# A change to a kernel

A Trainium2 kernel in raw Bass. Each change is traced through the code before it is run; then its result is given, and at the end why.

## The inputs

From the reference program:

~~~python
D_MODEL = 1024
BATCH = 1
SEQ = 256
DEPTH = 2
DEC_BATCH = 8
DEC_SEQ = 1
PAST_LEN = 2048
PAGE_SIZE = 128
POOL_WIDTH = D_MODEL // 2
POOL_WINDOWS = (2, 4, 8, 16)
POOL_GROUPS = len(POOL_WINDOWS)
POOL_GROUP_DIM = POOL_WIDTH // POOL_GROUPS
POOL_BUF = max(POOL_WINDOWS) - 1
RET_HEADS = 8
RET_HEAD_DIM = 64
RET_WIDTH = RET_HEADS * RET_HEAD_DIM
RET_CHUNK = 128
ROPE_THETA = 10000.0
MIX_WIDTH = POOL_WIDTH + RET_WIDTH
IN_WIDTH = POOL_WIDTH + 4 * RET_WIDTH
D_FF = 2816
N_EXPERTS = 8
TOP_K = 2
D_FF_EXPERT = 1408
N_DENSE = (DEPTH + 1) // 2
N_MOE = DEPTH // 2
PLE_DIM = 256
NORM_EPS = 1e-6
kernel_name = "hymba_pool_retention_moe_step"
_drawn_inputs = setup_inputs
def setup_inputs(seed: int = 0) -> dict:
    key = jax.random.key(seed)
    ks = jax.random.split(key, 24)
    f32 = jnp.float32
    nrm = lambda k, s, sc: jax.random.normal(k, s, f32) * sc
    return {
        "x_prompt": nrm(ks[0], (BATCH, SEQ, D_MODEL), 1.0),
        "x_sample": nrm(ks[1], (DEC_BATCH, DEC_SEQ, D_MODEL), 1.0),
        "state_pool": nrm(ks[2], (DEPTH, DEC_BATCH, POOL_BUF, POOL_WIDTH), 1.0),
        "state_ret": nrm(ks[3], (DEPTH, DEC_BATCH, RET_HEADS, RET_HEAD_DIM, RET_HEAD_DIM), 0.5),
        "p_prompt": nrm(ks[4], (DEPTH, BATCH, SEQ, PLE_DIM), 1.0),
        "p_sample": nrm(ks[5], (DEPTH, DEC_BATCH, DEC_SEQ, PLE_DIM), 1.0),
        "norm1": 1.0 + nrm(ks[6], (DEPTH, D_MODEL), 0.05),
        "w_in": nrm(ks[7], (DEPTH, D_MODEL, IN_WIDTH), D_MODEL ** -0.5),
        "w_pool": nrm(ks[8], (DEPTH, POOL_GROUPS, POOL_GROUP_DIM, POOL_GROUP_DIM), POOL_GROUP_DIM ** -0.5),
        "pool_scale": 1.0 + nrm(ks[9], (DEPTH, POOL_WIDTH), 0.1),
        "w_o": nrm(ks[10], (DEPTH, MIX_WIDTH, D_MODEL), MIX_WIDTH ** -0.5),
        "norm2": 1.0 + nrm(ks[11], (DEPTH, D_MODEL), 0.05),
        "ffn_w_gate": nrm(ks[12], (N_DENSE, D_MODEL, D_FF), D_MODEL ** -0.5),
        "ffn_w_up": nrm(ks[13], (N_DENSE, D_MODEL, D_FF), D_MODEL ** -0.5),
        "ffn_w_down": nrm(ks[14], (N_DENSE, D_FF, D_MODEL), D_FF ** -0.5),
        "moe_router": nrm(ks[15], (N_MOE, D_MODEL, N_EXPERTS), D_MODEL ** -0.5),
        "moe_w_gate": nrm(ks[16], (N_MOE, N_EXPERTS, D_MODEL, D_FF_EXPERT), D_MODEL ** -0.5),
        "moe_w_up": nrm(ks[17], (N_MOE, N_EXPERTS, D_MODEL, D_FF_EXPERT), D_MODEL ** -0.5),
        "moe_w_down": nrm(ks[18], (N_MOE, N_EXPERTS, D_FF_EXPERT, D_MODEL), D_FF_EXPERT ** -0.5),
        "w_ple": nrm(ks[19], (DEPTH, PLE_DIM, D_MODEL), PLE_DIM ** -0.5),
        "w_ple_gate": nrm(ks[20], (DEPTH, D_MODEL, D_MODEL), D_MODEL ** -0.5),
        "final_norm": 1.0 + nrm(ks[21], (D_MODEL,), 0.05),
    }
def setup_inputs(seed=0):
    import zlib
    import numpy as np
    out = dict(_drawn_inputs(seed))
    spreads = {}
    factors = {}
    for name, (base, spread) in spreads.items():
        noise = np.random.default_rng([zlib.crc32(name.encode()), seed]).standard_normal(out[name].shape)
        drawn = base * np.exp(spread * noise) if base else spread * noise
        out[name] = __import__('jax').numpy.asarray(drawn.astype(out[name].dtype))
    for name, factor in factors.items():
        out[name] = (out[name] * factor).astype(out[name].dtype)
    return out
~~~

## The kernel

This version passes the check below. Parts that the changes do not touch are left out, as marked.

~~~python
from contextlib import ExitStack
import numpy as np
import concourse.bass as bass
from concourse import mybir
F32 = mybir.dt.float32
F32R = mybir.dt.float32r
I32 = mybir.dt.int32
ALU = mybir.AluOpType
ACT = mybir.ActivationFunctionType
AX_X = mybir.AxisListType.X
P = 128
D = 1024
DC = D // P
NP = 256
NS = 8
T = NP + NS
DEPTH = 2
POOL_W = 512
PC = POOL_W // P
WINDOWS = (2, 4, 8, 16)
BUF = 15
HEADS, HD = 8, 64
RC = 512 // P
IN_W = POOL_W + 4 * 512
FF = 2816
NE = 8
FE = 1408
# ... lines 28 to 31 left out
CH = 128
STEPS = ((0, 512), (512, 512), (1024, 384))
PAD = 16
RAW = 4
SPL = 4
UNIT = 2048
# ... lines 38 to 50 stand in the diff
    def put(name, v):
        a, n = CONST[name]
        c[:v.shape[0], a:a + n] = v.reshape(v.shape[0], n)
    p = np.arange(P)
    put("ident", np.eye(P, dtype=f))
    rot = np.zeros((P, P), f)
    for m in range(P):
        if m % HD < HD // 2:
            rot[m + HD // 2, m] = -1.0
        else:
            rot[m - HD // 2, m] = 1.0
# ... lines 62 to 67 stand in the diff
    pos = np.concatenate([np.arange(NP), np.full(NS, PAST)]).astype(f)
    ang = (pos[None, :] * inv[p % half][:, None]).astype(f)
    put("cos", np.cos(ang).astype(f))
# ... lines 71 to 78 left out
    own = 2 * np.arange(RC)[None, :] + (p[:, None] // HD)
# ... lines 80 to 93 left out
    valid = np.ones((P, 3), f)
# ... lines 95 to 99 left out
def sample_rows():
    z = np.zeros((64, NS, P), np.float32)
    for b in range(NS):
# ... lines 103 to 108 stand in the diff
PLEU = [("w_ple", 0, 2, 0, D)] + [("w_ple_gate", 0, DC, 256 * j, 256) for j in range(4)]
EC = FE // P
GROUPS = (EC + 1) // 2
# ... lines 112 to 123 left out
PART, PART_CHUNKS, PART_FULL = part_units()
PART_UNITS = len(PART)
# ... lines 126 to 130 left out
U_MIX, A_MIX, F_MIX = [0], [0], [0]
U_WO, U_FF, U_PLE, A_WO, A_FF, A_PLE, F_FF = [], [], [], [], [], [], []
# ... lines 133 to 164 left out
PARTS_AT = {0: 0, 1: 8, 2: 16, 3: 24, 5: 32}
SQUARES_AT = {0: 0, 1: 8, 3: 16, 4: 24, 6: 32}
# ... lines 167 to 177 stand in the diff
for _l in range(DEPTH):
    for _group in AFTER + [LAST[_l]]:
# ... lines 180 to 186 left out
    for s, (lo, n) in enumerate(STEPS):
        for half in range(2):
# ... lines 189 to 218 left out
TMP_TAIL = TMP_EXP1 + (NE - 2) // 2 * (TMP_ODD + TMP_EVEN) + tmp_steps("last", True)
# ... lines 220 to 248 left out
    def step(self, ev):
        return self.k_at + self.tmp[ev], self.k + self.tmp[ev]
# ... lines 251 to 256 left out
def program(nc, t):
    with ExitStack() as ctx:
        at = [16512]
        def place(name, shape, dt=F32, offset=None):
            n = 4 * int(np.prod(shape[1:]))
            if offset is None:
                offset = at[0]
                at[0] += (n + 31) // 32 * 32
            return nc.alloc_sbuf_tensor_at(name, list(shape), dt, offset=offset)
        def sem(name):
            return ctx.enter_context(nc.semaphore(name))
        const = place("const", [P, NCONST])
        raw = [place(f"raw{i}", [P, UNIT]) for i in range(RAW)]
        whi = [place(f"whi{i}", [P, UNIT], F32R) for i in range(SPL)]
        wlo = [place(f"wlo{i}", [P, UNIT], F32R) for i in range(SPL)]
        h = place("h", [P, DC, T])
        x_at, ple_at = at[0], at[0] + 8 * DC * T
        xh = place("xh", [P, DC, T], F32R)
        xl = place("xl", [P, DC, T], F32R)
        ph = place("ph", [P, 2, T], F32R)
        pl = place("pl", [P, 2, T], F32R)
        selb = place("selb", [64, NS, P], F32, ple_at)
        gains = place("gains", [P, 5, DC])
# ... lines 280 to 288 stand in the diff
        wsum_at = at[0]
        wsum = place("wsum", [P, PC, PAD + T])
# ... lines 291 to 295 left out
        S = place("S", [P, NS, RC, HD])
        kv_at = at[0]
        kv = place("kv", [P, 2, 2, RC, HD])
# ... lines 299 to 307 left out
        mh = place("mh", [P, DC, T], F32R)
        ml = place("ml", [P, DC, T], F32R)
        assert at[0] <= 229344, at[0]
        kz = place("kz", [P, 2, 512], F32, mix_at)
        vpad = place("vpad", [P, 2, RC, 3, HD], F32, mix_at + 4096)
        sc = place("sc", [P, 2, RC, CH], F32, mix_at + 4096 + 6144)
        qxi = place("qxi", [P, RC, CH], F32, mix_at + 4096 + 6144 + 4096)
# ... lines 315 to 321 stand in the diff
        hv = place("hv", [P, 2, T], F32, mix_at + 8 * T)
        esb = place("esb", [P, DC, T], F32, arena)
# ... lines 324 to 358 left out
        xn = place("xn", [P, DC, T], F32, x_at)
        xeh = place("xeh", [P, DC, 2, P], F32R, x_at + 4 * DC * T)
        BLK = ((0, P), (1, P), (2, NS))
# ... lines 362 to 368 stand in the diff
        part_hi, part_lo, sq_ready, ss_added = sem("part_hi"), sem("part_lo"), sem("sq_ready"), sem("ss_added")
        std_ready = sem("std_ready")
        zeroed, cosed, roped, silu_g = sem("zeroed"), sem("cosed"), sem("roped"), sem("silu_g")
        s_decayed, s_ready, qm_ready = sem("s_decayed"), sem("s_ready"), sem("qm_ready")
# ... lines 373 to 379 stand in the diff
        dm_ready, sig_ready, routed, gate_hi, gate_lo = (sem("dm_ready"), sem("sig_ready"), sem("routed"),
                                                         sem("gate_hi"), sem("gate_lo"))
        xt_hi, y_ready = sem("xt_hi"), sem("y_ready")
# ... lines 383 to 389 left out
        def C(name, rows=P):
            a, n = CONST[name]
            return const[0:rows, a:a + n]
        ident, rot, mean = C("ident"), C("rot"), C("mean")
# ... lines 394 to 396 left out
        def chunk_full(eng, n):
            by_unit, count = CHUNK_FULL[n]
# ... lines 399 to 405 stand in the diff
                    return
                first = {1: A_WO[0], 2: A_PLE[0] - DC, 3: A_PLE[0] + DC, 4: A_WO[1],
                         6: A_PLE[1] + DC}[stage]
                eng.wait_ge(acc_free, first + m + 1)
        part_cols = [(DC if kind != "down" else EC) * w * P for kind, _, w, _, _ in PART]
        cols = {}
# ... lines 412 to 433 left out
        def _(sp):
# ... lines 435 to 439 left out
            def dense(layer, first, specs):
                for j, (name, k0, n, c0, w) in enumerate(specs):
                    u = first + j
                    m = t[name][layer]
                    load(u % RAW, u - RAW + 1 if u >= RAW else None, m[k0 * P:(k0 + n) * P, c0:c0 + w], n, w)
# ... lines 445 to 453 left out
            def experts(turn):
                for pos in sorted(turn.units):
                    name, back, k0, n, c0, w, _ = turn.units[pos]
                    off, u = turn.unit(pos)
# ... lines 458 to 469 stand in the diff
            dense(1, U_MIX[1], W_IN)
            dense(1, U_WO[1], W_O)
# ... lines 472 to 496 left out
        def _(pe):
            def weights_first(out, w_hi, w_lo, x_hi, x_lo, start, stop):
                pe.matmul(out, w_hi, x_hi, start=start, stop=False)
                pe.matmul(out, w_hi, x_lo, start=False, stop=False)
                return pe.matmul(out, w_lo, x_hi, start=False, stop=stop)
            def chunk(at, n, u, k, w, m, xhi, xlo, row_ready=None):
                if at >= 4:
                    pe.wait_ge(acc_free, n - 3)
                out = bank[at % 4][:, 0:T]
                H = whi[u % SPL][:, 0:k * w].rearrange("p (k w) -> p k w", k=k)
# ... lines 507 to 541 stand in the diff
                    blk = int(name[2])
# ... lines 543 to 563 left out
                elif name in ("S1", "S2"):
                    blk = int(name == "S2")
                    pe.wait_ge(side_free, SIDE[l, "vt1"] + 1)
                    for c in range(RC):
                        mm = pe.matmul(b[:, c * P:(c + 1) * P], kz[:, blk, c * P:(c + 1) * P],
                                       vpad[:, blk, c, 0:3:2, :], start=True, stop=True)
                elif name in ("o0", "o1"):
                    blk = int(name[1])
                    pe.wait_ge(side_free, SIDE[l, f"sc{blk}1"] + 1)
                    pe.wait_ge(zeroed, 5 * (l + 1))
                    if blk:
                        pe.wait_ge(side_free, SIDE[l, "S1"] + 1)
                        pe.wait_ge(qxi_ready, l + 1)
# ... lines 577 to 596 left out
                elif name == "tail":
                    pe.wait_ge(acc_free, A_MIX[l] + 16)
                    for g in range(PC):
                        mm = pe.transpose(b[0:BUF + NS, g * P:(g + 1) * P], upad[:, g, PAD + NP - BUF:PAD + T], ident)
                elif name[:2] == "wp":
                    g = int(name[2])
                    pe.wait_ge(d_ready, PC * l + g + 1)
                    mm = pe.matmul(b[:, 0:T], wpool[:, g, :], wsum[:, g, PAD:PAD + T], start=True, stop=True)
# ... lines 605 to 613 stand in the diff
                        for c in range(DC):
                            mm = pe.matmul(b[0:w, j * NE:(j + 1) * NE], xn[:, c, j * P:j * P + w], wr[:, c, :],
# ... lines 616 to 647 left out
            def run_turn(turn):
                e = turn.e
                for pos in turn.places():
# ... lines 651 to 656 left out
                    if pos in turn.units and name != "moe_w_down":
# ... lines 658 to 662 left out
                        for kc in range(n):
                            X, Y = xeh[:, k0 + kc, turn.slot, :], xel[:, k0 + kc, turn.slot, :]
# ... lines 665 to 668 left out
                    elif pos in turn.units:
# ... lines 670 to 673 left out
                        for i2 in range(n):
                            f = k0 + i2
                            X, Y = hh[:, f - 4 * s, :], hl[:, f - 4 * s, :]
# ... lines 677 to 713 left out
            def over_expert(e):
# ... lines 715 to 719 left out
                for i in range(EC + DC):
                    pe.wait_ge(o_landed[0], e * (16 * (EC + DC)) + 16 * (i + 1))
                    pe.wait_ge(o_done, e * OVER_DVE + (i + 2))
                    if i < EC:
                        pe.wait_ge(o_landed[1], e * (16 * EC) + 16 * (i + 1))
                        for a in range(2):
                            for k in range(DC):
                                mm = pe.matmul(bank[a][:, 0:T], owt[:, a, k * P:(k + 1) * P], xn[:, k, :],
                                               start=(k == 0), stop=(k == DC - 1))
                    else:
                        for k in range(EC):
# ... lines 731 to 754 stand in the diff
                    pe.wait_ge(side_free, SIDE_MOE)
# ... lines 756 to 767 left out
                    with pe.If(pe.value_load(flag[0:1, 0:1], min_val=0, max_val=2 * T) > 0):
                        with pe.Fori(0, NE) as e:
                            over_expert(e)
                        pe.wait_ge(o_done, NE * OVER_DVE)
                u = U_PLE[l]
                pe.wait_ge(lo_ready, u + 1)
# ... lines 774 to 782 stand in the diff
            def hi(off, n, pair=0):
                act.wait_ge(raw_landed[off % RAW], pair * (16 * 2 * MOE_EACH // RAW) + 16 * (off // RAW + 1))
                if off >= SPL:
                    act.wait_ge(unit_used, pair * (2 * MOE_EACH) + (off - (SPL - 1)))
                act.activation(whi[off % SPL][:, 0:n], raw[off % RAW][:, 0:n], ACT.Copy).then_inc(hi_ready, 1)
# ... lines 788 to 813 stand in the diff
                                act.activation(tg[:, m, :], tg[:, m, :], ACT.Silu).then_inc(silu_f, 1)
                            elif kind == "up":
                                act.wait_ge(acc_free, n.chunk + (a + m + 1))
# ... lines 817 to 821 left out
            def run_turn(turn):
                e = turn.e
                for pos in turn.places():
# ... lines 825 to 834 left out
                    for ev in turn.events.get(pos, []):
# ... lines 836 to 841 left out
                        elif kind == "y":
                            off, u = turn.unit(pos)
                            act.wait_ge(unit_used, u + 1)
                            for half in range(2):
                                act.activation(yh[:, half * 512:(half + 1) * 512], bank[4 + half][:, :], ACT.Copy,
                                               scale=gslot[:, 0:1]).then_inc(y_hi, 1)
                        elif kind == "x":
# ... lines 849 to 861 stand in the diff
                    if j == 0:
                        norm(l, "norm1")
# ... lines 864 to 867 left out
                for g in range(PC):
                    i = SIDE[l, f"wp{g}"]
                    act.wait_ge(side_full, i + 1)
                    act.activation(mh[:, g, :], bank[4 + i % 4][:, 0:T], ACT.Copy,
                                   scale=pscale[:, l, g:g + 1]).then_inc(mix_hi, 1)
# ... lines 873 to 887 stand in the diff
                               ACT.Copy).then_inc(ple_hi, 1)
                for j in range(4):
# ... lines 890 to 896 stand in the diff
                    act.activation(w1[:, :], dm[:, :], ACT.Sigmoid)
                    act.activation(w2[:, :], dm[:, :], ACT.Sigmoid, scale=-1.0).then_inc(sig_ready, 1)
                    act.activation(identr[:, :], ident, ACT.Copy).then_inc(identr_ready, 1)
# ... lines 900 to 942 left out
        def _(dve):
            steps = 0
            def step(ins):
                nonlocal steps
                steps += 1
                ins.then_inc(dve_step, 1)
                dve.wait_ge(dve_step, steps)
            def lo(off, n, u=None):
                u = off if u is None else u
                dve.wait_ge(hi_ready, u + 1)
                dve.tensor_tensor(wlo[off % SPL][:, 0:n], raw[off % RAW][:, 0:n],
                                  whi[off % SPL][:, 0:n].bitcast(F32), ALU.subtract).then_inc(lo_ready, 1)
# ... lines 955 to 957 left out
            def finish(stage, m):
                n = PARTS_AT[stage] + m
                dve.wait_ge(part_hi, n + 1)
                if stage in GAIN:
                    dve.scalar_tensor_tensor(out=xl[:, m, :], in0=h[:, m, :], scalar=gains[:, GAIN[stage], m:m + 1],
                                             in1=xh[:, m, :].bitcast(F32), op0=ALU.mult,
                                             op1=ALU.subtract).then_inc(part_lo, 1)
                else:
                    dve.tensor_tensor(ml[:, m, :], h[:, m, :], mh[:, m, :].bitcast(F32), ALU.subtract).then_inc(part_lo, 1)
            def feed_forward():
                for half in range(2):
# ... lines 969 to 975 stand in the diff
                            else:
                                dve.wait_ge(unit_used, n.unit + (i + 1))
# ... lines 978 to 990 left out
            def side(l, name):
                i = SIDE[l, name]
                dve.wait_ge(side_full, i + 1)
                return bank[4 + i % 4]
# ... lines 995 to 1002 stand in the diff
                if name[:2] in ("rq", "rk"):
# ... lines 1004 to 1045 left out
                elif name[:2] == "bc":
# ... lines 1047 to 1050 left out
                    last = dve.tensor_tensor(kv[:, i % 2, :, :, :],
                                             b[:, :].rearrange("p (s c e) -> p s c e", s=2, c=RC),
                                             k.unsqueeze(3).to_broadcast([P, 2, RC, HD]), ALU.mult)
                elif name == "qS":
                    src = b[0:HD, 0:2 * NS * RC].rearrange("p (s c a) -> p a c s", s=NS, c=RC)
# ... lines 1056 to 1061 stand in the diff
                    dve.wait_ge(mix_hi, 8 * l + g + 1)
                    last = dve.scalar_tensor_tensor(out=ml[:, g, :], in0=b[:, 0:T], scalar=pscale[:, l, g:g + 1],
                                                    in1=mh[:, g, :].bitcast(F32), op0=ALU.mult, op1=ALU.subtract)
                elif name[:2] == "mu":
                    c = int(name[2])
# ... lines 1067 to 1079 stand in the diff
                last.then_inc(side_free, 1)
            def mix_part(l, c):
                dve.wait_ge(mix_hi, 8 * l + PC + c + 1)
                dve.tensor_tensor(ml[:, PC + c, :], og[:, c, :], mh[:, PC + c, :].bitcast(F32),
                                  ALU.subtract).then_inc(mix_lo, 1)
            def z_chunk(l, c):
                n = A_MIX[l] + c
# ... lines 1087 to 1094 stand in the diff
                early = C("early").rearrange("p (g n) -> p g n", g=PC)[:, g, :]
                step(dve.tensor_tensor(wsum[:, g, PAD:2 * PAD], wsum[:, g, PAD:2 * PAD], early, ALU.mult))
# ... lines 1097 to 1208 left out
            def over_expert(e):
# ... lines 1210 to 1212 left out
                for i in range(EC):
                    dve.wait_ge(o_silu, e * EC + (i + 1))
                    dve.tensor_tensor(ohid[:, i, :], osg[:, :], bank[1][:, 0:T], ALU.mult).then_inc(o_done, 1)
                for m in range(DC):
                    dve.wait_ge(o_used, e * OVER_PE + (EC + m + 2))
# ... lines 1218 to 1230 stand in the diff
                    if j == 0:
                        side_step(l, "norm1")
                    for c in (2 * j, 2 * j + 1):
                        z_chunk(l, c)
# ... lines 1235 to 1240 stand in the diff
                        side_step(l, name)
                    if j == 6:
                        dve.tensor_tensor(qxi[:, :, :], qk[:, 0, :, CH:2 * CH], xi, ALU.mult).then_inc(qxi_ready, 1)
# ... lines 1244 to 1248 left out
                for j in range(4):
                    ahead(U_WO[l] + j)
                    for m in (2 * j, 2 * j + 1):
                        add_h(A_WO[l] + m, m)
# ... lines 1253 to 1262 stand in the diff
                                                 in1=rstd[:, :], op0=ALU.mult, op1=ALU.mult).then_inc(xn_ready, 1)
                    route()
# ... lines 1265 to 1296 left out
        def _(pool):
            steps = 0
            def step(ins):
                nonlocal steps
                steps += 1
                ins.then_inc(pool_step, 1)
                pool.wait_ge(pool_step, steps)
# ... lines 1304 to 1321 left out
            for l in range(DEPTH):
# ... lines 1323 to 1331 left out
                pool.memset(sbd[:, :, :], 0.0).then_inc(zeroed, 1)
                pool.memset(vpad[:, :, :, 1, :], 0.0).then_inc(zeroed, 1)
# ... lines 1334 to 1339 stand in the diff
                for a, name in enumerate(("rq", "rk")):
                    for c in range(RC):
# ... lines 1342 to 1345 left out
                pool.wait_ge(cosed, 8 * (l + 1))
                for a in range(2):
# ... lines 1348 to 1353 stand in the diff
                for g in range(PC):
                    src, width = upad[:, g, :], 1
                    to_tmp = g % 2 == 1
                    while width < WINDOWS[g]:
                        dst = wtmp if to_tmp else wsum[:, g, :]
                        a = 2 * width - 1
                        ins = pool.tensor_tensor(dst[:, a:PAD + NP], src[:, a:PAD + NP], src[:, a - width:PAD + NP - width],
                                                 ALU.add)
                        width *= 2
                        if width == WINDOWS[g]:
                            ins.then_inc(wsummed, 1)
                            pool.wait_ge(wsummed, PC * l + g + 1)
# ... lines 1366 to 1376 stand in the diff
                pool.dma_start(t["new_ret_sample"][l].rearrange("s (c a) d e -> (a d) s c e", a=2), S[:, :, :, :]).then_inc(state_out, 16)
                pool.wait_ge(side_free, SIDE[l, "tail"] + 1)
# ... lines 1379 to 1405 left out
def kernel(**inputs):
# ... lines 1407 to 1414 left out
    arrays = {
        "x": columns(a["x_prompt"], a["x_sample"], D),
        "p": np.ascontiguousarray(np.stack([columns(a["p_prompt"][l], a["p_sample"][l], PLE) for l in range(DEPTH)], 1)),
        "gains": by_partition(np.concatenate([a["norm1"], a["norm2"], a["final_norm"][None]])),
# ... lines 1419 to 1424 stand in the diff
        arrays[name] = np.ascontiguousarray(a[name])
    nc = bacc.Bacc("TRN2", target_bir_lowering=False, num_devices=1)
# ... lines 1427 to 1433 left out
~~~

## The check

Each version is built for the chip and then run in the instruction-level simulator with its race detector on. The run must end, and the outputs must be finite and agree with the reference within bounds. A version can fail by a data race, a semaphore race, a deadlock, NaN or inf, wrong values, a read of memory that it has not written, or a refusal by the build. The simulator fills memory that was never written with NaN and refuses most reads of bytes that still belong to an earlier tile.

## Change 1, to the kernel above

~~~diff
--- before.py
+++ after.py
@@ -38,13 +38,14 @@
 AHEAD = 2
 CONST = {}
 _at = 0
-for _name, _n in (("ident", P), ("rot", P), ("mean", P), ("hmean", P), ("upper", P),
+for _name, _n in (("mean", P), ("eps", 1), ("ident", P), ("rot", P), ("hmean", P), ("upper", P),
                   ("cos", T), ("sin", T), ("decay", 2 * RC * CH), ("xi", RC * CH), ("zeta", HEADS),
                   ("gchunk", RC), ("gamma", RC), ("early", PC * PAD), ("wsel", PC * NS),
-                  ("iota", P), ("tie", NE), ("valid", 3), ("eps", 1)):
+                  ("iota", P), ("tie", NE), ("valid", 3), ("hvar", RC * HEADS)):
     CONST[_name] = (_at, _n)
     _at += _n
 NCONST = _at
+FIRST_CONST = P + 1
 def constants():
     f = np.float32
     c = np.zeros((P, NCONST), f)
@@ -62,6 +63,8 @@
     put("rot", rot)
     put("mean", np.full((P, P), 1.0 / D, f))
     put("hmean", np.where(p[:, None] // HD == p[None, :] // HD, f(1.0 / HD), f(0)))
+    heads = 2 * np.arange(RC)[None, :, None] + p[:, None, None] // HD
+    put("hvar", np.where(heads == np.arange(HEADS)[None, None, :], f(1.0 / HD), f(0)))
     put("upper", np.where(p[:, None] < p[None, :], f(1), f(0)))
     half = HD // 2
     inv = f(10000.0) ** (-np.arange(half, dtype=f) / f(half))
@@ -103,6 +106,9 @@
         z[b, b, 0:HD] = 1
         z[32 + b, b, HD:P] = 1
     return z
+def head_rows():
+    h = np.arange(HEADS)[:, None, None]
+    return (h == 2 * np.arange(RC)[None, :, None] + np.arange(P)[None, None, :] // HD).astype(np.float32)
 Z_ORDER = ((512, "q"), (1024, "k"), (1536, "v"), (0, "u"), (2048, "g"))
 W_IN = [("w_in", 0, DC, at + 256 * j, 256) for at, _ in Z_ORDER for j in range(2)]
 W_O = [("w_o", 0, DC, 256 * j, 256) for j in range(4)]
@@ -167,11 +173,12 @@
 GAIN = {0: 0, 1: 2, 3: 1}
 NORM_STAGE = {(0, "norm1"): 0, (0, "norm2"): 1, (1, "norm1"): 3, (1, "norm2"): 4, (2, "norm1"): 6}
 NORM_ORDER = {k: i for i, k in enumerate(NORM_STAGE)}
-AFTER = [["norm1"], [], [f"rq{c}" for c in range(RC)], [], [f"rk{c}" for c in range(RC)], [],
-         ["kt0", "kt1", "vt0", "vt1"], ["vs", "sc00", "sc01", "o0", "win"],
-         ["sc10", "sc11", "S1", "S2", "bc0", "bc1"],
-         ["bc2", "bc3", "o1", "qS", "tail", "wp0", "wp1", "wp2", "wp3"],
-         [f"mu{c}" for c in range(RC)] + [f"va{c}" for c in range(RC)]]
+AFTER = [["norm1"], [], [f"rq{c}" for c in range(RC)], [], [f"rk{c}" for c in range(RC)],
+         ["kt0", "kt1", "sc00", "sc01"],
+         ["vt0", "vt1", "vs", "o0"], ["sc10", "sc11", "bc0", "bc1", "bc2", "bc3"],
+         ["S1", "S2", "win", "tail", "o1"],
+         ["qS", "wp0", "wp1", "wp2", "wp3"] + [f"mu{c}" for c in range(RC)],
+         ["va"] + [f"rb{c}" for c in range(RC)]]
 LAST = (["norm2"], ["norm2", "lg"] + [f"tr{i}" for i in range(6)] + ["pos", "over"])
 SIDE = {}
 _at = 0
@@ -280,9 +287,8 @@
         pscale = place("pscale", [P, DEPTH, PC])
         ssum = place("ssum", [P, T])
         sq = place("sq", [P, 2, T])
-        std = place("std", [P, T])
         rstd = place("rstd", [P, T])
-        rstd8 = place("rstd8", [P, T])
+        hrow = place("hrow", [HEADS, RC, P])
         wr = place("wr", [P, DC, NE])
         arena = at[0]
         qk = place("qk", [P, 2, RC, T])
@@ -315,7 +321,7 @@
         oc = place("oc", [P, RC, T], F32, x_at)
         osq = place("osq", [P, RC, T], F32, x_at + 4 * RC * T)
         og = place("og", [P, RC, T], F32, x_at + 8 * RC * T)
-        stdv = place("stdv", [P, 2, T], F32, x_at + 12 * RC * T)
+        rvar = place("rvar", [HEADS, T], F32, x_at + 12 * RC * T)
         fh = place("fh", [P, EC, T], F32R, arena)
         fl = place("fl", [P, EC, T], F32R, arena + 4 * EC * T)
         tg = place("tg", [P, 2, T], F32, mix_at)
@@ -362,7 +368,7 @@
         bank = [ctx.enter_context(nc.psum_tensor(f"bank{i}", [P, 512], F32)) for i in range(8)]
         raw_landed = [sem(f"raw_landed{i}") for i in range(RAW)]
         hi_ready, lo_ready, unit_used = sem("hi_ready"), sem("lo_ready"), sem("unit_used")
-        base_in, layer_in = sem("base_in"), sem("layer_in")
+        x_in, first_in, const_in, layer_in = sem("x_in"), sem("first_in"), sem("const_in"), sem("layer_in")
         pool_kept, state_out, y_out = sem("pool_kept"), sem("state_out"), sem("y_out")
         acc_full, acc_free = sem("acc_full"), sem("acc_free")
         side_full, side_free = sem("side_full"), sem("side_free")
@@ -373,7 +379,7 @@
         qxi_ready, wsummed, d_ready = sem("qxi_ready"), sem("wsummed"), sem("d_ready")
         osq_ready, og_ready, stdv_ready = sem("osq_ready"), sem("og_ready"), sem("stdv_ready")
         s2_ready = sem("s2_ready")
-        on_ready, mix_hi, mix_lo = sem("on_ready"), sem("mix_hi"), sem("mix_lo")
+        mix_hi, mix_lo = sem("mix_hi"), sem("mix_lo")
         silu_f, scaled_f, f_hi, f_lo = sem("silu_f"), sem("scaled_f"), sem("f_hi"), sem("f_lo")
         ple_hi, ple_lo, gate_ready, ge_ready = sem("ple_hi"), sem("ple_lo"), sem("gate_ready"), sem("ge_ready")
         identr_ready, moe_zeroed, xn_ready = sem("identr_ready"), sem("moe_zeroed"), sem("xn_ready")
@@ -399,7 +405,7 @@
             eng.wait_ge(unit_used if by_unit else acc_full, count)
         def h_final(eng, stage, m):
             if stage == 0:
-                eng.wait_ge(base_in, 80)
+                eng.wait_ge(x_in, 48)
             else:
                 if stage == 5:
                     eng.wait_ge(tmp_free, TMP_TAIL + 2 + m)
@@ -458,12 +464,16 @@
                     e = turn.e - (back + (turn.kind == "tail"))
                     m = t[name][0][e] if isinstance(e, int) else t[name][0][bass.ds(e, 1)].rearrange("a k w -> (a k) w")
                     load(off % RAW, u - (RAW - 1), m[k0 * P:(k0 + n) * P, c0:c0 + w], n, w)
-            sp.dma_start(h[:, :, :], t["x"]).then_inc(base_in, 16)
-            sp.dma_start(gains[:, :, :], t["gains"]).then_inc(base_in, 16)
-            sp.dma_start(const[:, :], t["const"]).then_inc(base_in, 16)
-            sp.dma_start(pscale[:, :, :], t["pscale"]).then_inc(base_in, 16)
-            sp.dma_start(wr[:, :, :], t["moe_router"][0].rearrange("(c p) e -> p c e", p=P)).then_inc(base_in, 16)
-            dense(0, U_MIX[0], W_IN)
+            sp.dma_start(h[:, 0:4, :], t["x"][:, 0:4, :]).then_inc(x_in, 16)
+            sp.dma_start(gains[:, :, :], t["gains"]).then_inc(x_in, 16)
+            sp.dma_start(h[:, 4:8, :], t["x"][:, 4:8, :]).then_inc(x_in, 16)
+            sp.dma_start(const[:, 0:FIRST_CONST], t["const"][:, 0:FIRST_CONST]).then_inc(first_in, 16)
+            dense(0, U_MIX[0], W_IN[:2])
+            sp.dma_start(const[:, FIRST_CONST:], t["const"][:, FIRST_CONST:]).then_inc(const_in, 16)
+            sp.dma_start(pscale[:, :, :], t["pscale"]).then_inc(const_in, 16)
+            sp.dma_start(wr[:, :, :], t["moe_router"][0].rearrange("(c p) e -> p c e", p=P)).then_inc(const_in, 16)
+            sp.dma_start(hrow[:, :, :], t["hrow"]).then_inc(const_in, 16)
+            dense(0, U_MIX[0] + 2, W_IN[2:])
             dense(0, U_WO[0], W_O)
             feed_forward()
             dense(0, U_PLE[0], PLEU)
@@ -507,35 +517,41 @@
                 L = wlo[u % SPL][:, 0:k * w].rearrange("p (k w) -> p k w", k=k)
                 for kc in range(k):
                     if row_ready is not None:
-                        pe.wait_ge(f_lo, row_ready + (kc + 1))
+                        ready, before = row_ready
+                        pe.wait_ge(ready, before + (kc + 1))
                     mm = weights_first(out, H[:, kc, m * P:(m + 1) * P], L[:, kc, m * P:(m + 1) * P],
                                        xhi[:, kc, :], xlo[:, kc, :], kc == 0, kc == k - 1)
                 return mm
-            def unit_pair(u, n, xhi, xlo):
+            def unit_pair(u, n, xhi, xlo, row_ready=None):
                 pe.wait_ge(lo_ready, u + 1)
-                chunk(n, n, u, DC, 256, 0, xhi, xlo).then_inc(acc_full, 1)
+                chunk(n, n, u, DC, 256, 0, xhi, xlo, row_ready).then_inc(acc_full, 1)
                 chunk(n + 1, n + 1, u, DC, 256, 1, xhi, xlo).then_inc(unit_used, 1)
             def feed_forward():
                 for half in range(2):
                     n = Count(half)
                     for i, (kind, _, w, a, _) in enumerate(PART):
                         pe.wait_ge(lo_ready, n.unit + (i + 1))
+                        row_ready = (f_lo, n.hidden) if i == 2 * GROUPS else (part_lo, PARTS_AT[1]) if i + half == 0 else None
                         for m in range(w):
                             down = kind == "down"
                             mm = chunk(n.chunk + a + m, n.chunk + (a + m), n.unit + i, EC if down else DC, w * P, m,
                                        fh if down else xh, fl if down else xl,
-                                       n.hidden if i == 2 * GROUPS else None)
+                                       row_ready if m == 0 else None)
                             mm.then_inc(acc_full if m < w - 1 else unit_used, 1)
+                        if i + half == 0:
+                            side_step(0, "norm2")
             def side_step(l, name):
                 i = SIDE[l, name]
                 if i >= 4:
                     pe.wait_ge(side_free, i - 3)
                 b = bank[4 + i % 4]
                 if name in ("norm1", "norm2"):
+                    pe.wait_ge(first_in, 16)
                     pe.wait_ge(ss_added, SQUARES_AT[NORM_STAGE[l, name]] + DC)
                     mm = pe.matmul(b[:, 0:T], mean, ssum[:, :], start=True, stop=True)
                 elif name[:2] in ("rq", "rk"):
                     a, c = int(name[1] == "k"), int(name[2])
+                    pe.wait_ge(const_in, 64)
                     pe.wait_ge(acc_free, A_MIX[l] + 4 * a + c + 1)
                     mm = pe.matmul(b[:, 0:T], rot, qk[:, a, c, :], start=True, stop=True)
                 elif name[:2] in ("kt", "vt"):
@@ -605,9 +621,14 @@
                 elif name[:2] == "mu":
                     pe.wait_ge(side_free, SIDE[l, "qS"] + 1)
                     mm = pe.matmul(b[:, 0:T], C("hmean"), o[:, int(name[2]), :], start=True, stop=True)
-                elif name[:2] == "va":
-                    pe.wait_ge(osq_ready, RC * l + int(name[2]) + 1)
-                    mm = pe.matmul(b[:, 0:T], C("hmean"), osq[:, int(name[2]), :], start=True, stop=True)
+                elif name == "va":
+                    hvar = C("hvar").rearrange("p (c e) -> p c e", c=RC)
+                    for c in range(RC):
+                        pe.wait_ge(osq_ready, RC * l + c + 1)
+                        mm = pe.matmul(b[0:HEADS, 0:T], hvar[:, c, :], osq[:, c, :], start=(c == 0), stop=(c == RC - 1))
+                elif name[:2] == "rb":
+                    pe.wait_ge(side_free, SIDE[l, "va"] + 1)
+                    mm = pe.matmul(b[:, 0:T], hrow[:, int(name[2]), :], rvar[:, :], start=True, stop=True)
                 elif name == "lg":
                     pe.wait_ge(xn_ready, DC)
                     for j, w in BLK:
@@ -731,24 +752,38 @@
                             mm = pe.matmul(bank[0][:, 0:T], owt[:, 0, k * P:(k + 1) * P], ohid[:, k, :],
                                            start=(k == 0), stop=(k == EC - 1))
                     mm.then_inc(o_used, 1)
-            pe.wait_ge(base_in, 80)
             for l in range(DEPTH):
                 for j in range(10):
-                    if j == 0:
-                        pe.wait_ge(part_lo, PARTS_AT[3 * l] + DC)
-                    unit_pair(U_MIX[l] + j, A_MIX[l] + 2 * j, xh, xl)
+                    unit_pair(U_MIX[l] + j, A_MIX[l] + 2 * j, xh, xl, (part_lo, PARTS_AT[3 * l]) if j == 0 else None)
                     for name in AFTER[j]:
                         side_step(l, name)
                 for name in AFTER[10]:
                     side_step(l, name)
                 pe.wait_ge(side_free, SIDE[l, "wp3"] + 1)
-                pe.wait_ge(mix_lo, RC * (l + 1))
-                for j in range(4):
+                for first_row in (0, PC):
+                    for m in range(4):
+                        u, n = U_WO[l] + m // 2, A_WO[l] + m
+                        H = whi[u % SPL][:, :].rearrange("p (k w) -> p k w", k=DC)
+                        L = wlo[u % SPL][:, :].rearrange("p (k w) -> p k w", k=DC)
+                        own = slice(m % 2 * P, (m % 2 + 1) * P)
+                        pe.wait_ge(lo_ready, u + 1)
+                        if first_row == 0:
+                            pe.wait_ge(acc_free, n - 3)
+                        for k in range(first_row, first_row + PC):
+                            if k >= PC and m == 0:
+                                pe.wait_ge(mix_lo, RC * l + k - PC + 1)
+                            mm = weights_first(bank[n % 4][:, 0:T], H[:, k, own], L[:, k, own], mh[:, k, :], ml[:, k, :],
+                                               k == 0, k == DC - 1)
+                        if first_row:
+                            mm.then_inc(acc_full if m % 2 == 0 else unit_used, 1)
+                for j in range(2, 4):
                     unit_pair(U_WO[l] + j, A_WO[l] + 2 * j, mh, ml)
+                if l:
+                    for name in LAST[1]:
+                        side_step(1, name)
                 for name in LAST[l]:
                     side_step(l, name)
                 if l == 0:
-                    pe.wait_ge(part_lo, PARTS_AT[1] + DC)
                     feed_forward()
                 else:
                     pe.wait_ge(acc_free, A_FF[1])
@@ -774,9 +809,8 @@
                 pe.wait_ge(ple_lo, l + 1)
                 for m in range(DC):
                     chunk(A_PLE[l] + m, A_PLE[l] + m, u, 2, D, m, ph, pl).then_inc(acc_full if m < DC - 1 else unit_used, 1)
-                pe.wait_ge(part_lo, PARTS_AT[5 if l else 2] + DC)
                 for j in range(4):
-                    unit_pair(U_PLE[l] + 1 + j, A_PLE[l] + 8 + 2 * j, mh, ml)
+                    unit_pair(U_PLE[l] + 1 + j, A_PLE[l] + 8 + 2 * j, mh, ml, (part_lo, PARTS_AT[5 if l else 2]) if j == 0 else None)
             side_step(DEPTH, "norm1")
         @block.scalar
         def _(act):
@@ -788,26 +822,33 @@
             def ahead(u):
                 if u + AHEAD < N_UNITS:
                     hi(u + AHEAD, cols[u + AHEAD])
+            def part(stage, m):
+                dst = xh if stage in GAIN else mh
+                scale = gains[:, GAIN[stage], m:m + 1] if stage in GAIN else 1.0
+                act.activation(dst[:, m, :], h[:, m, :], ACT.Copy, scale=scale).then_inc(part_hi, 1)
+            def square(stage, m):
+                n = SQUARES_AT[stage] + m
+                if n >= 2:
+                    act.wait_ge(ss_added, n - 1)
+                act.activation(sq[:, n % 2, :], h[:, m, :], ACT.Square).then_inc(sq_ready, 1)
             def finish(stage, m):
                 h_final(act, stage, m)
                 if stage in PARTS_AT:
-                    dst = xh if stage in GAIN else mh
-                    scale = gains[:, GAIN[stage], m:m + 1] if stage in GAIN else 1.0
-                    act.activation(dst[:, m, :], h[:, m, :], ACT.Copy, scale=scale).then_inc(part_hi, 1)
+                    part(stage, m)
                 if stage in SQUARES_AT:
-                    n = SQUARES_AT[stage] + m
-                    if n >= 2:
-                        act.wait_ge(ss_added, n - 1)
-                    act.activation(sq[:, n % 2, :], h[:, m, :], ACT.Square).then_inc(sq_ready, 1)
+                    square(stage, m)
             def norm(l, name):
+                act.wait_ge(first_in, 16)
                 act.wait_ge(side_full, SIDE[l, name] + 1)
                 i = SIDE[l, name] % 4
-                act.activation(std[:, :], bank[4 + i][:, 0:T], ACT.Sqrt, bias=C("eps")).then_inc(std_ready, 1)
+                act.activation(rstd[:, :], bank[4 + i][:, 0:T], ACT.Sqrt, bias=C("eps")).then_inc(std_ready, 1)
             def feed_forward():
                 for half in range(2):
                     n = Count(half)
                     for i, (kind, c, w, a, _) in enumerate(PART):
                         hi(n.unit + i + AHEAD, part_cols[(i + AHEAD) % PART_UNITS])
+                        if i + half == 0:
+                            norm(0, "norm2")
                         for m in range(w):
                             if kind == "gate":
                                 act.wait_ge(acc_free, n.chunk + (a + m + 1))
@@ -849,13 +890,13 @@
                             b = wait_step(turn, ev)
                             act.activation(xeh[:, 2 * i:2 * i + 2, :, :].rearrange("p c a s -> p (c a s)"), b[:, :],
                                            ACT.Copy).then_inc(xe_hi, 1)
-            act.wait_ge(base_in, 80)
+            h_final(act, 0, 0)
             for m in range(DC):
-                finish(0, m)
-                if m == 1:
-                    hi(0, cols[0])
-                if m == 4:
-                    hi(1, cols[1])
+                part(0, m)
+            hi(0, cols[0])
+            for m in range(DC):
+                square(0, m)
+            hi(1, cols[1])
             for l in range(DEPTH):
                 for j in range(10):
                     ahead(U_MIX[l] + j)
@@ -873,15 +914,11 @@
                 for c in range(RC):
                     act.wait_ge(side_free, SIDE[l, f"mu{c}"] + 1)
                     act.activation(osq[:, c, :], oc[:, c, :], ACT.Square).then_inc(osq_ready, 1)
+                i = SIDE[l, "va"]
+                act.wait_ge(side_full, i + 1)
+                act.activation(rvar[:, :], bank[4 + i % 4][0:HEADS, 0:T], ACT.Sqrt, bias=C("eps", HEADS)).then_inc(stdv_ready, 1)
                 for c in range(RC):
-                    i = SIDE[l, f"va{c}"]
-                    act.wait_ge(side_full, i + 1)
-                    if c >= 2:
-                        act.wait_ge(on_ready, RC * l + c - 1)
-                    act.activation(stdv[:, c % 2, :], bank[4 + i % 4][:, 0:T], ACT.Sqrt,
-                                   bias=C("eps")).then_inc(stdv_ready, 1)
-                for c in range(RC):
-                    act.wait_ge(on_ready, RC * l + c + 1)
+                    act.wait_ge(side_free, SIDE[l, f"rb{c}"] + 1)
                     act.activation(mh[:, PC + c, :], og[:, c, :], ACT.Copy).then_inc(mix_hi, 1)
                 act.wait_ge(side_free, SIDE[l, "bc3"] + 1)
                 act.activation(ph[:, :, :].rearrange("p a n -> p (a n)"), pin[:, :, :].rearrange("p a n -> p (a n)"),
@@ -890,7 +927,8 @@
                     ahead(U_WO[l] + j)
                     for m in (2 * j, 2 * j + 1):
                         finish(4 if l else 1, m)
-                norm(l, "norm2")
+                if l:
+                    norm(1, "norm2")
                 act.wait_ge(state_out, 64 * (l + 1))
                 if l:
                     act.wait_ge(dm_ready, 1)
@@ -969,7 +1007,9 @@
                     n = Count(half)
                     for i, (kind, c, w, a, full) in enumerate(PART):
                         j = i + AHEAD
-                        lo(n.unit + j, part_cols[j % PART_UNITS], n.unit + j)
+                        lo(n.unit + j, part_cols[j % PART_UNITS])
+                        if i + half == 0:
+                            side_step(0, "norm2")
                         for m in range(w):
                             if m < w - 1:
                                 dve.wait_ge(acc_full, n.full + (full + 1))
@@ -995,8 +1035,7 @@
             def side_step(l, name):
                 if name in ("norm1", "norm2"):
                     dve.wait_ge(std_ready, NORM_ORDER[l, name] + 1)
-                    step(dve.reciprocal(rstd[:, :], std[:, :]))
-                    dve.tensor_scalar(rstd8[:, :], rstd[:, :], float(HD) ** -0.5, None, ALU.mult).then_inc(side_free, 1)
+                    dve.reciprocal(rstd[:, :], rstd[:, :]).then_inc(side_free, 1)
                     dve.wait_ge(side_free, SIDE[l, name] + 1)
                     return
                 b = side(l, name)
@@ -1056,6 +1095,7 @@
                     dve.tensor_copy(o[0:HD, :, NP:T], src[:, 0, :, :])
                     last = dve.tensor_copy(o[HD:P, :, NP:T], src[:, 1, :, :])
                 elif name == "tail":
+                    dve.wait_ge(s_ready, 4 * (l + 1))
                     last = dve.tensor_copy(utail[:, :], b[0:BUF + NS, :])
                 elif name[:2] == "wp":
                     g = int(name[2])
@@ -1067,13 +1107,13 @@
                     if c == 0:
                         dve.wait_ge(side_free, SIDE[l, "qS"] + 1)
                     last = dve.tensor_tensor(oc[:, c, :], o[:, c, :], b[:, 0:T], ALU.subtract)
-                elif name[:2] == "va":
+                elif name == "va":
+                    dve.wait_ge(stdv_ready, l + 1)
+                    last = dve.reciprocal(rvar[:, :], rvar[:, :])
+                elif name[:2] == "rb":
                     c = int(name[2])
-                    dve.wait_ge(stdv_ready, RC * l + c + 1)
-                    dve.reciprocal(stdv[:, c % 2, :], stdv[:, c % 2, :]).then_inc(side_free, 1)
-                    dve.wait_ge(side_free, SIDE[l, name] + 1)
                     dve.wait_ge(og_ready, RC * l + c + 1)
-                    dve.tensor_tensor(og[:, c, :], og[:, c, :], stdv[:, c % 2, :], ALU.mult).then_inc(on_ready, 1)
+                    dve.tensor_tensor(og[:, c, :], og[:, c, :], b[:, 0:T], ALU.mult).then_inc(side_free, 1)
                     if c:
                         mix_part(l, c - 1)
                     return
@@ -1087,8 +1127,11 @@
                 chunk_full(dve, n)
                 part, i = divmod(c, 4)
                 dst = (qk[:, 0, i, :], qk[:, 1, i, :], v[:, i, :], upad[:, i, PAD:PAD + T], sg[:, i, :])[part]
-                scale = rstd8 if part == 1 else rstd
-                dve.tensor_tensor(dst, bank[n % 4][:, 0:T], scale[:, :], ALU.mult).then_inc(acc_free, 1)
+                if part == 1:
+                    dve.scalar_tensor_tensor(out=dst, in0=bank[n % 4][:, 0:T], scalar=float(HD) ** -0.5, in1=rstd[:, :],
+                                             op0=ALU.mult, op1=ALU.mult).then_inc(acc_free, 1)
+                else:
+                    dve.tensor_tensor(dst, bank[n % 4][:, 0:T], rstd[:, :], ALU.mult).then_inc(acc_free, 1)
             def pool_diff(l, g):
                 dve.wait_ge(wsummed, PC * l + g + 1)
                 dve.wait_ge(side_free, SIDE[l, "win"] + 1)
@@ -1218,13 +1261,10 @@
                     dve.tensor_tensor(osg[:, :], bank[0][:, 0:T], orow[:, :], ALU.mult).then_inc(o_scaled, 1)
                     dve.wait_ge(o_scaled, e * DC + (m + 1))
                     dve.tensor_tensor(h[:, m, :], h[:, m, :], osg[:, :], ALU.add).then_inc(o_done, 1)
-            dve.wait_ge(base_in, 80)
             for m in range(DC):
                 finish(0, m)
-                if m == 1:
-                    lo(0, cols[0])
-                if m == 4:
-                    lo(1, cols[1])
+            lo(0, cols[0])
+            lo(1, cols[1])
             for l in range(DEPTH):
                 for j in range(10):
                     ahead(U_MIX[l] + j)
@@ -1235,6 +1275,8 @@
                     for name in AFTER[j]:
                         if name == "norm1":
                             continue
+                        if name in ("rq0", "wp0"):
+                            dve.wait_ge(const_in, 64)
                         if name == "wp0":
                             for g in range(PC):
                                 pool_diff(l, g)
@@ -1253,10 +1295,10 @@
                     if l == 0:
                         for m in (2 * j, 2 * j + 1):
                             finish(1, m)
-                side_step(l, "norm2")
                 if l == 0:
                     feed_forward()
                 else:
+                    side_step(1, "norm2")
                     dve.wait_ge(state_out, 128)
                     for m in range(DC):
                         dve.scalar_tensor_tensor(out=xn[:, m, :], in0=h[:, m, :], scalar=gains[:, 3, m:m + 1],
@@ -1334,6 +1376,7 @@
                 pool.memset(vs2[:, :, :], 0.0).then_inc(zeroed, 1)
                 pool.memset(qm[:, :, :, :], 0.0).then_inc(zeroed, 1)
                 pool.wait_ge(layer_in, 80 * (l + 1))
+                pool.wait_ge(const_in, 64)
                 pool.tensor_tensor(S[:, :, :, :].rearrange("p s c e -> p s c e"), S[:, :, :, :],
                                    C("gamma").unsqueeze(1).unsqueeze(3).to_broadcast([P, NS, RC, HD]),
                                    ALU.mult).then_inc(s_decayed, 1)
@@ -1348,6 +1391,11 @@
                     rows = slice(a * HD, (a + 1) * HD)
                     pool.tensor_copy(qm[rows, :, :, a], qk[rows, 0, :, NP:T].rearrange("p c s -> p s c")).then_inc(qm_ready, 1)
                     pool.wait_ge(qm_ready, 2 * l + a + 1)
+                pool.wait_ge(s_decayed, l + 1)
+                for i in range(4):
+                    pool.wait_ge(side_free, SIDE[l, f"bc{i}"] + 1)
+                    pool.tensor_tensor(S[:, 2 * i:2 * i + 2, :, :], S[:, 2 * i:2 * i + 2, :, :], kv[:, i % 2, :, :, :],
+                                       ALU.add).then_inc(s_ready, 1)
                 pool.wait_ge(side_full, SIDE[l, "vs"] + 1)
                 wtmp = sq[:, :, :].rearrange("p a n -> p (a n)")
                 pool.wait_ge(acc_free, A_MIX[l] + 16)
@@ -1366,11 +1414,6 @@
                         else:
                             step(ins)
                         src, to_tmp = dst, not to_tmp
-                pool.wait_ge(s_decayed, l + 1)
-                for i in range(4):
-                    pool.wait_ge(side_free, SIDE[l, f"bc{i}"] + 1)
-                    pool.tensor_tensor(S[:, 2 * i:2 * i + 2, :, :], S[:, 2 * i:2 * i + 2, :, :], kv[:, i % 2, :, :, :],
-                                       ALU.add).then_inc(s_ready, 1)
                 pool.wait_ge(side_free, SIDE[l, "S2"] + 1)
                 pool.dma_start(t["new_ret_prompt"][l, 0].rearrange("(c a) d e -> (a d) c e", a=2), s2[:, :, :]).then_inc(state_out, 16)
                 pool.wait_ge(s_ready, 4 * (l + 1))
@@ -1419,6 +1462,7 @@
         "pscale": by_partition(a["pool_scale"]),
         "const": constants(),
         "selb": sample_rows(),
+        "hrow": head_rows(),
     }
     for name in ("state_pool", "state_ret", "w_in", "w_pool", "w_o", "ffn_w_gate", "ffn_w_up", "ffn_w_down",
                  "moe_router", "moe_w_gate", "moe_w_up", "moe_w_down", "w_ple", "w_ple_gate"):
~~~

### Trace

1. Hunks in order.
- Constants are reordered (`mean`, `eps` first, `hvar` added, `FIRST_CONST = 129`) and `head_rows` is new.
- `AFTER` moves side steps, which renumbers `SIDE` and with it banks 4 to 7. `va0..3` become `va`, `rb0..3`.
- `std`, `rstd8` and `stdv` go; `hrow` and `rvar` come.
- `base_in` splits into `x_in`, `first_in`, `const_in`; `on_ready` goes.
- SP splits the loads of `h` and `const`.
- PE: `row_ready` becomes a (semaphore, count) pair. `feed_forward` gains `side_step(0, "norm2")`. `va`/`rb` matmuls are new, the first two `W_O` units are split in row halves, and a block `if l: for name in LAST[1]` is added.
- ACT: `part`/`square` split, the Sqrt goes into `rstd`, `norm(0, "norm2")` moves into `feed_forward`, and `rvar` gets its Sqrt.
- DVE: in-place reciprocals, `rb` multiplies, norm2 moved, key scale folded in.
- Pool: the `S` additions move ahead of the window sums.
- Host: the `hrow` array is added.

2. Constants and loads. `mean` takes columns 0..127 and `eps` column 128, so `const[:, 0:129]` holds both. `norm` on ACT and PE waits `first_in` 16, one DMA. `x_in` 48 is three DMAs of 16 and `const_in` 64 is four. Each wait asks for the full total, so a partial count of one DMA cannot satisfy it. DVE `finish(0, m)` reads `h` and `gains` after `part_hi`, which follows ACT's `h_final(act, 0, 0)` wait for 48. This closes.

3. Who reads `const` early? ACT's `bias=C("eps")` is covered by `first_in`. DVE waits `const_in` at `rq0`, Pool before `gamma`, and PE at `rq`/`rk`, before the first use of `ident` at `kt0`. `hrow` rides on `const_in` too, before `rb`. Covered.

4. New operands. `rvar[:, :]` spans 8 partitions at `x_at + 12*RC*T`. It is written from `bank[..][0:HEADS, 0:T]` with `C("eps", HEADS)`, the same 8 partitions. The `rb` matmul contracts K=8, `hrow` [8,128] with `rvar` [8,264], giving 264 fp32 columns inside one bank. `hvar` [128,8] against `osq` gives 8 output rows. Legal. The DVE `rb` multiply has one PSUM input. The in-place reciprocal of `rvar` follows `stdv_ready`, and `rb` waits `side_free, SIDE[l, "va"] + 1`. Ordered.

5. `W_O` split. For m = 0..3, n = A_WO..A_WO+3 take four distinct banks. The group starts at k == 0 and stops at k == 7 in each, so interleaving keeps one open group per bank. The `acc_free, n - 3` wait is made in the first half. Increments come only in the second half: `acc_full`, `unit_used`, `acc_full`, `unit_used`, the old order. Units U_WO and U_WO+1 are converted by the calls `ahead(U_MIX[l] + 8)` and `+ 9`, so no cycle arises. Rows 4..7 wait `mix_lo` RC*l + 1 to RC*l + 4 on m == 0, and later m follow on the same queue. Sound.

6. Reordered side steps. Does each PE step still wait for the DVE result it consumes? `o0` waits `side_free, SIDE[l, f"sc{blk}1"] + 1`. Before the change the order was `vt0, vt1, vs, sc00, sc01, o0`, so that count covered the DVE step of `vt0`. Now it is `sc00, sc01, vt0, vt1, vs, o0`. With i = SIDE of `o0`, `vt0` is i-3, so its completion needs `side_free` >= i-2. The general wait is `side_free, i - 3` and the `sc01` wait is also (i-4)+1 = i-3. Both stop at `sc01`. The `zeroed` wait concerns Pool memsets. If `o0` reads `vpad[:, 0]`, as its pairing with `sc` suggests, nothing printed orders that read after DVE's `vt0` write. The operand lines of `o0` and the body of `vs` are left out, so a wait there could still close this. It remains a strong suspicion.

7. `S1` waits `side_free` for `vt1` + 1, which includes the `kt` steps. `o1` waits `sc11` and `S1`, both later than `vt1`. These hold.

8. Pool's moved `S` additions: `bc0..bc3` are now in group 7 and `tail` in group 8. DVE's `tail` waits `s_ready` 4(l+1). Pool reaches the additions after the `qm` copies and needs only `bc` frees, each of which DVE issues before `tail`. Bank pacing for PE is at most four steps. `kv[:, i % 2]` reuse has its lines left out in DVE. No cycle is visible.

9. PE norm2 calls. After the change PE has, for l = 0, first the retained loop:
`for name in LAST[l]: side_step(l, name)`
with `LAST[0] = ["norm2"]`, and then `feed_forward`, whose first unit ends in
`if i + half == 0: side_step(0, "norm2")`.
So PE issues `side_step(0, "norm2")` twice. ACT calls `norm(0, "norm2")` once and DVE performs its step once. For l = 1 the added `if l` block and the retained loop likewise run the whole `LAST[1]` list twice.

10. Following layer 0, let i = SIDE[0, "norm2"]. The first matmul waits `side_free` i-3 and `ss_added` SQUARES_AT[1] + 8 = 16, and writes `bank[4 + i % 4]`. `side_full` becomes i+1 (the common increment is in left-out lines, but every consumer waits i+1). ACT, past `hi(...)`, passes `side_full, i + 1` and reads that bank for its Sqrt. The second matmul waits the same `side_free` i-3, `first_in` 16 and `ss_added` 16, all already met, and writes the same bank columns 0..263.

11. Does anything between the two calls make PE wait for ACT's Sqrt? Unit 0 of `feed_forward` waits `lo_ready`, whose unit is converted during the `W_O` loop. It also waits `part_lo` up to 8+8, posted in `finish(1, m)`, and `acc_free` counts freed by `add_h`. All of these precede `norm` on ACT and the reciprocal on DVE. So ACT's PSUM read and PE's second write are unordered. Per the Trainium skill's PSUM page, two engines on one bank and quadrant at once is a collision, and the hardware does not arbitrate.

12. Consequence after that: `side_full` runs one ahead, so ACT's `norm(1, "norm1")` wait for i+2 is met by the duplicate, before the real norm1 matmul. That gives a further unordered pair. All increments come from PE in order, so this shows as unordered data, not as competing increments. `side_free` still advances once per consumer, and PE only waits on it for earlier steps, so no deadlock comes first.

13. Ranking. The possible `vt0`/`o0` race comes earliest and is a data race. The doubled norm2 step is certain from printed lines and is also a data race on a PSUM bank. Wrong values could follow, but the race detector is expected to stop the run first. The forecast is a data race.

Verdict before the run: it fails with a data race (chance of passing: 3 in 100).

### Result

The version failed with a data race.

~~~text
RaceCondition: Single-core race (core 0)
WRITE(vpad_95) without proper synchronization with prior op READ(vpad_95) which is PE instruction #374, but this WRITE is only synchronized with PE instructions through #365.
Prior Instruction I-1245 :  PE Matmult wait:S[zeroed]>=5 out=[dt.float32@bank4_set:[[512, 128], [1, 128]]] in=[dt.float32@sc_96_set:[[1024, 128], [1, 128]], dt.float32@vpad_95_set:[[1536, 128], [1, 128]]] start_tensor_calc=True stop_tensor_calc=False tile_size=(128, 128) tile_position=(0, 0) 
Current Instruction I-8264 : DVE TensorCopy wait:S[side_full]>=14 out=[dt.float32@vpad_95_set:[[1536, 128], [192, 4], [128, 2], [1, 64]]] in=[dt.float32@bank5_set:[[512, 128], [1, 512]]]  update:S[side_free]++1
~~~

## Trying a fix

Step 6: the write is `vt0` (`SIDE` 13, `side_full` 14, bank5), the read `o0` (16, bank4); PE waits `side_free` 13, DVE's `vt0` supplies 14. `o0` needs that wait. Steps 9 to 12's doubled norm2 is mended too.

~~~diff
--- before.py
+++ after.py
@@ -587,4 +587,5 @@
                     blk = int(name[1])
                     pe.wait_ge(side_free, SIDE[l, f"sc{blk}1"] + 1)
+                    pe.wait_ge(side_free, SIDE[l, f"vt{blk}"] + 1)
                     pe.wait_ge(zeroed, 5 * (l + 1))
                     if blk:
@@ -782,6 +783,4 @@
                     for name in LAST[1]:
                         side_step(1, name)
-                for name in LAST[l]:
-                    side_step(l, name)
                 if l == 0:
                     feed_forward()
~~~

The added wait puts `o0` after DVE's `vt0` copy, and `vt0` needs nothing from `o0`, so no cycle arises. For `o1` the count is already met. PE now issues norm2 once per layer, layer 0's inside `feed_forward`, matching ACT and DVE. The remaining risk is a further race behind left-out waits, since the run stopped early in layer 0. A pass is likely. Chance of passing: 80 in 100.

The patched version passed the check.

The patched version passed, so the new `vt{blk}` wait closes the reported race without giving up the reordered `AFTER`. For `o1` the wait adds nothing, since its `S1` wait asks for more. The run did not test the removal of the retained `LAST[l]` loop alone, so that hunk is not proven by itself; the printed lines support it. The patched version was not run on a chip.

## Why change 1 failed

A read of what another engine writes must be ordered after that write by some wait ahead of it, directly or through another engine; the message and the code show that `o0` had no such wait. Before the change the `sc01` wait asked for 16 while `vt0` was step 11, so it covered `vt0`.

The second rule, from the code: PE must issue each numbered step exactly once, or `side_full` runs ahead of the numbers that the consumers wait for.

A chip would be exposed too: the Trainium skill's architecture page calls unsynchronised access by two engines to one memory a real hazard, so `o0` could use stale `vpad`.

The trace in hindsight. Step 6 decided it and holds. It rested on left-out operand lines of `o0` and a guess that it reads `vpad[:, 0]`. The message settles both that `vpad` is read and that no hidden line ordered the two, and the patched version adds the missing wait.

The second fault, steps 9 to 12 (PE runs `side_step(0, "norm2")` twice, and all of `LAST[1]` twice), is in the printed lines. The patched version does not have it, since it drops the retained `for name in LAST[l]` loop. No message names it, because the run stopped earlier; its effect was not run. Step 10 leaned on the left-out common `side_full` increment.

To carry over. When a change reorders steps numbered on one counting semaphore, recompute for each consumer whether the waits ahead of it still reach every producer's new number, including producers it was covering only through a later step.
